# A change to a kernel

A Trainium2 kernel in raw Bass. Each change is traced through the code before it is run; then its result is given, and at the end why.

## The inputs

From the reference program:

~~~python
D_MODEL = 2048
BATCH = 1
SEQ = 256
DEPTH = 2
CHUNK = 64
Q_BLOCK = 128
HEAD_DIM = 128
N_HEADS = D_MODEL // HEAD_DIM
H_SB = N_HEADS // 3
H_FOX = N_HEADS // 3
H_DIFF = N_HEADS - H_SB - H_FOX
MIX_WIDTH = N_HEADS * HEAD_DIM
DIFF_HALF = HEAD_DIM // 2
N_IN = 3 * MIX_WIDTH + H_FOX
N_EXPERTS = 16
N_GROUPS = 4
EXPERTS_PER_GROUP = N_EXPERTS // N_GROUPS
TOP_K = 2
D_EXPERT = D_MODEL // 4
EPS = 1e-6
kernel_name = 'hybrid_diff_sb_fox_groupmoe_trunk'
_drawn_inputs = setup_inputs
def setup_inputs(seed: int = 0) -> dict:
    key = jax.random.key(seed)
    ks = jax.random.split(key, 24)
    f32 = jnp.float32
    nrm = lambda k, shape, sc: jax.random.normal(k, shape, f32) * sc
    gain = lambda k, shape: 1.0 + 0.02 * jax.random.normal(k, shape, f32)
    res_scale = (2.0 * DEPTH) ** -0.5
    return {
        'x': jax.random.normal(ks[0], (BATCH, SEQ, D_MODEL), f32),
        'attn_norm': gain(ks[1], (DEPTH, D_MODEL)),
        'w_in': nrm(ks[2], (DEPTH, D_MODEL, N_IN), D_MODEL ** -0.5),
        'b_forget': jax.random.uniform(ks[3], (DEPTH, H_FOX), f32, 1.0, 6.0),
        'qnorm_diff': gain(ks[4], (DEPTH, DIFF_HALF)),
        'knorm_diff': gain(ks[5], (DEPTH, DIFF_HALF)),
        'lam_q1': nrm(ks[6], (DEPTH, DIFF_HALF), 0.1),
        'lam_k1': nrm(ks[7], (DEPTH, DIFF_HALF), 0.1),
        'lam_q2': nrm(ks[8], (DEPTH, DIFF_HALF), 0.1),
        'lam_k2': nrm(ks[9], (DEPTH, DIFF_HALF), 0.1),
        'subln_diff': gain(ks[10], (DEPTH, HEAD_DIM)),
        'onorm_sb': gain(ks[11], (DEPTH, HEAD_DIM)),
        'qnorm_fox': gain(ks[12], (DEPTH, HEAD_DIM)),
        'knorm_fox': gain(ks[13], (DEPTH, HEAD_DIM)),
        'onorm_fox': gain(ks[14], (DEPTH, HEAD_DIM)),
        'w_out': nrm(ks[15], (DEPTH, MIX_WIDTH, D_MODEL), MIX_WIDTH ** -0.5 * res_scale),
        'ffn_norm': gain(ks[16], (DEPTH, D_MODEL)),
        'w_router': nrm(ks[17], (D_MODEL, N_EXPERTS), D_MODEL ** -0.5),
        'router_bias': nrm(ks[18], (N_EXPERTS,), 0.01),
        'w_gate': nrm(ks[19], (DEPTH, N_EXPERTS, D_MODEL, D_EXPERT), D_MODEL ** -0.5),
        'w_up': nrm(ks[20], (DEPTH, N_EXPERTS, D_MODEL, D_EXPERT), D_MODEL ** -0.5),
        'w_down': nrm(ks[21], (DEPTH, N_EXPERTS, D_EXPERT, D_MODEL), D_EXPERT ** -0.5 * res_scale),
    }
def setup_inputs(seed=0):
    import zlib
    import numpy as np
    out = dict(_drawn_inputs(seed))
    spreads = {}
    factors = {}
    for name, (base, spread) in spreads.items():
        noise = np.random.default_rng([zlib.crc32(name.encode()), seed]).standard_normal(out[name].shape)
        drawn = base * np.exp(spread * noise) if base else spread * noise
        out[name] = jnp.asarray(drawn.astype(out[name].dtype))
    for name, factor in factors.items():
        out[name] = (out[name] * factor).astype(out[name].dtype)
    return out
~~~

## The kernel

This version passes the check below. Parts that the changes do not touch are left out, as marked.

~~~python
from contextlib import ExitStack, contextmanager
import numpy as np
import concourse.bass as bass
from concourse import mybir
F32 = mybir.dt.float32
F32R = mybir.dt.float32r
I32 = mybir.dt.int32
U32 = mybir.dt.uint32
ALU = mybir.AluOpType
ACT = mybir.ActivationFunctionType
AX = mybir.AxisListType.X
P = 128
D, SEQ, DEPTH = 2048, 256, 2
NT = SEQ // P
NC = D // P
HD = 128
NH = D // HD
HB = HC = NH // 3
HA = NH - HB - HC
WIN = 3 * D
FPAD = HC + 1
NE, NG, F = 16, 4, D // 4
EG = NE // NG
EPS = 1e-6
SLOTS = P
BIG = 1e30
NOWHERE = 1048576.0
# ... lines 28 to 33 stand in the diff
NBLOCKS = (IN_UNITS + OUT_UNITS) // 4
RAW = 4
CUT = 4
QA, KA, VA = 0, HA * HD, 2 * HA * HD
QB, KB, VB = 3 * HA * HD, (3 * HA + HB) * HD, (3 * HA + 2 * HB) * HD
QC = 3 * (HA + HB) * HD
KC, VC = QC + HC * HD, QC + 2 * HC * HD
HEADS = [(g, i) for i in range(HA) for g in "abc" if i < {"a": HA, "b": HB, "c": HC}[g]]
QKV = {"a": (QA, KA, VA), "b": (QB, KB, VB), "c": (QC, KC, VC)}
MIX = {"a": 0, "b": HA, "c": HA + HB}
HALVES_A = 4 * HA
NORMS = HALVES_A + 2 * HC
SPAN = P + SEQ
# ... lines 47 to 55 left out
_at = 0
for _name, _n in (("ident", P), ("before", P), ("ones", P), ("before2", P), ("upto", P), ("after", P),
                  ("ndist", SPAN), ("causal", P), ("slot", P), ("token", NT), ("gcode", NT * NG),
                  ("ecode", NT * NE), ("rbias", NE)):
# ... lines 60 to 65 stand in the diff
    def put(name, v):
        t[:, CN[name][0]:CN[name][1]] = v
    put("ident", i == j)
    put("before", i < j)
# ... lines 70 to 73 left out
    q = np.concatenate([np.broadcast_to(i, (P, P)), np.broadcast_to(i + P, (P, SEQ))], 1)
    k = np.concatenate([np.arange(P), np.arange(SEQ)])[None, :]
# ... lines 76 to 99 left out
class Tally:
    def __init__(self, e, sems, start=None, counted=()):
# ... lines 102 to 110 left out
    def due(self, k, n=1):
        e = self.e
        self.n[k] = self.n.get(k, 0) + n
        if k in self.reg:
            if k not in self.base:
                self.base[k] = e.snap(self.reg[k])
            value = self.base[k] + self.n[k]
        else:
            a, b = FIXED[k]
            value = self.start.get(k, 0) + self.n[k] + self.layer * a
            if b:
                if "rounds" not in self.base:
                    self.base["rounds"] = e.snap(self.rounds)
                value = value + self.base["rounds"] * b
        return value
    def fence(self):
        self.e.sem_inc(self.sems["fence"], 1)
    def by(self, k, n):
        return self.due(k, n - self.n.get(k, 0))
    def ahead(self, k, n):
        value = self.due(k, n)
        self.n[k] -= n
        return value
# ... lines 134 to 140 left out
    def loop(self, cm):
        self.fence()
        self.settle()
        fixed = {k: n for k, n in self.n.items() if k not in self.reg}
        with cm as i:
            self.base.clear()
            yield i
            self.settle()
            now = {k: n for k, n in self.n.items() if k not in self.reg}
            assert all(n == fixed.get(k, 0) for k, n in now.items()), (fixed, now)
# ... lines 151 to 161 left out
    def one_round(self):
        e = self.e
        go = e.alloc_register("go")
        self.fence()
        e.reg_mov(go, 1)
        self.settle()
        with self.loop(e.While(lambda: e.snap(go))):
            before = dict(self.n)
            yield
            e.wait_ge(self.sems["again_ready"], self.due("again_ready"))
            self.fence()
            e.reg_mov(go, e.value_load(self.again, min_val=0, max_val=1))
            if self.tells:
                e.sem_inc(self.sems["again_read"], 1)
            for k in self.n:
                if k not in self.reg:
                    assert self.n[k] - before.get(k, 0) in (0, FIXED[k][1]), (k, self.n[k])
                    self.n[k] = before.get(k, 0)
            e.reg_add(self.rounds, self.rounds, 1)
def trunk(nc, x_in, in_units, forget_w, out_units, expert_units, norms, small_in, const_in, router_in,
          rows_dram, picks_dram, out):
    with ExitStack() as ctx:
# ... lines 184 to 187 left out
        bank = [ctx.enter_context(nc.psum_tensor(f"bank{i}", [P, COLS], F32)) for i in range(8)]
        x = sb("x", [P, NT, D])
        xh = sb("xh", [P, NC, SEQ], F32R)
        xl = sb("xl", [P, NC, SEQ], F32R)
        proj = sb("proj", [P, NT, WIN])
# ... lines 193 to 195 left out
        wh = sb("wh", [P, CUT, HALF], F32R)
        wl = sb("wl", [P, CUT, HALF], F32R)
# ... lines 198 to 201 left out
        actTh = sb("actTh", [P, F // P, SLOTS], F32R)
        actTl = sb("actTl", [P, F // P, SLOTS], F32R)
# ... lines 204 to 219 left out
        def table(at, width, form=None, **sizes):
# ... lines 221 to 226 left out
        slots = table(480, 4 * NE, "p (n k) -> p n k", k=4)
# ... lines 228 to 233 left out
        ident, after, upto = cst("ident"), cst("after"), cst("upto")
        before, ones = cst("before"), cst("ones")
# ... lines 236 to 240 left out
        gathered = [spare[:, b * D:(b + 1) * D] for b in range(2)]
        expert_out = [spare[:, (2 + b) * D:(3 + b) * D] for b in range(2)]
        picked = gathered + expert_out
        act_tmp = spare[:, 4 * D:4 * D + F]
        act_rec = spare[:, 4 * D + F:4 * D + 2 * F]
# ... lines 246 to 252 stand in the diff
        for i in range(2):
            S[f"gather_landed{i}"] = sem(f"gather_landed{i}")
            S[f"scattered{i}"] = sem(f"scattered{i}")
        def tally(e, start=None, counted=(), tells=True):
            t = Tally(e, S, start, counted)
# ... lines 258 to 261 left out
        def _(e):
# ... lines 263 to 267 left out
            def load(units, at):
                for j in range(RAW):
                    e.wait_ge(S["lo_ready"], t_.due("lo_ready", 2))
# ... lines 271 to 280 left out
            e.wait_ge(S["x_ready"], NT * (2 * DEPTH + 1))
# ... lines 282 to 285 left out
        def _(e):
            t_ = tally(e, start={"out_ready": 1},
                       counted=("xt_banked", "out_ready", "scattered0", "scattered1"))
            with t_.layers() as layer:
# ... lines 290 to 305 left out
                def gather(k):
                    e.indirect_dma_start(gathered[k % 2], None, rows_dram[:, :],
                                         bass.IndirectOffsetOnAxis(ap=tok_at[:, k % NE, :], axis=0),
                                         bounds_check=SEQ - 1, oob_is_err=False)\
                        .then_inc(S[f"gather_landed{k % 2}"], 16)
                def scatter(k):
                    e.wait_ge(S["out_ready"], t_.due("out_ready"))
                    t_.fence()
                    e.indirect_dma_start(picks_dram[:, :],
                                         bass.IndirectOffsetOnAxis(ap=put_at[:, k, :], axis=0),
                                         expert_out[k % 2], None,
                                         bounds_check=2 * SEQ - 1, oob_is_err=False)\
                        .then_inc(S[f"scattered{k % 2}"], 16)
                def freed(k):
                    e.wait_ge(S[f"scattered{k % 2}"], t_.due(f"scattered{k % 2}", 16))
                    t_.fence()
                    e.sem_inc(S["out_free"], 1)
                with t_.one_round():
                    e.wait_ge(S["tables_ready"], t_.due("tables_ready"))
# ... lines 325 to 343 stand in the diff
        @block.scalar
        def _(e):
            act_ = nc.scalar.activation
            t_ = tally(e, start={"block_out": 2}, counted=(
                "cut_free", "raw_landed0", "raw_landed1", "raw_landed2", "raw_landed3",
                "xt_banked", "act_banked", "out_free", "act_done"))
            def cut(h):
                if h % 2 == 0:
                    e.wait_ge(S[f"raw_landed{h // 2 % RAW}"], t_.due(f"raw_landed{h // 2 % RAW}", 16))
                e.wait_ge(S["cut_free"], t_.due("cut_free"))
                act_(wh[:, h % CUT, :], raw[:, h // 2 % RAW, h % 2 * HALF:(h % 2 + 1) * HALF], ACT.Copy)\
                    .then_inc(S["hi_ready"], 1)
            def root(n):
                e.wait_ge(S["log_ready"], t_.due("log_ready"))
                act_(stat[:, 1, :, 0:n], stat[:, 0, :, 0:n], ACT.Ln).then_inc(S["act_done"], 1)
                e.wait_ge(S["act_done"], t_.due("act_done"))
                act_(stat[:, 1, :, 0:n], stat[:, 1, :, 0:n], ACT.Exp, scale=-0.5).then_inc(S["root_ready"], 1)
            def norm_rows():
# ... lines 362 to 364 left out
                for g in range(NC // 2):
                    e.wait_ge(S["t_banked"], t_.due("t_banked"))
                    act_(xh[:, 2 * g:2 * g + 2, :], bank[4 + g % 4][:, :].rearrange("p (c n) -> p c n", c=2),
                         ACT.Copy).then_inc(S["t_hi"], 1)
            e.wait_ge(S["start_landed"], 32)
            act_(rth[:, :, :], router_raw, ACT.Copy).then_inc(S["router_ready"], 1)
            e.wait_ge(S["router_ready"], 2)
            e.wait_ge(S["x_landed"], 16 * NT)
            with t_.layers():
# ... lines 374 to 376 left out
                act_(fch[:, :, :], fcr[:, :, :], ACT.Copy).then_inc(S["f_hi"], 1)
                e.wait_ge(S["lam_dots"], t_.due("lam_dots"))
                act_(lam[:, 0:2], lam[:, 0:2], ACT.Exp).then_inc(S["lam_exp"], 1)
                e.wait_ge(S["f_ready"], t_.due("f_ready"))
                act_(logf[:, 1, :, :], logf[:, 1, :, :], ACT.Exp).then_inc(S["act_done"], 1)
                e.wait_ge(S["act_done"], t_.due("act_done"))
                act_(logf[:, 1, :, :], logf[:, 1, :, :], ACT.Ln, bias=1.0).then_inc(S["f_log"], 1)
# ... lines 384 to 386 left out
                e.wait_ge(S["block_out"], t_.due("block_out", IN_UNITS // 4))
# ... lines 388 to 399 left out
                act_(ndcT[:, :], bank[6][0:HC, 0:SEQ], ACT.Copy, scale=-1.0).then_inc(S["dT_ready"], 1)
                def query(i):
                    g, _ = HEADS[i]
                    e.wait_ge(S["q_banked"], t_.by("q_banked", i + 1))
                    scale = {"a": sml("gqa"), "b": float(HD) ** -0.5, "c": sml("gqc")}[g]
                    act_(qkT[:, i % 2, 0, :], bank[4][:, 0:SEQ], ACT.Copy, scale=scale)\
                        .then_inc(S["qT_ready"], 1)
                def scores(i):
                    g, _ = HEADS[i]
                    b = i % 2
                    if g == "b":
# ... lines 411 to 413 left out
                        act_(score[:, b, 0, :], bank[2 * b][:, 0:SPAN], ACT.Copy).then_inc(S["z_ready"], 1)
                        e.wait_ge(S["nabs_ready"], t_.due("nabs_ready"))
                        act_(score[:, b, 1, :], score[:, b, 1, :], ACT.Exp).then_inc(S["act_done"], 1)
# ... lines 417 to 428 left out
                def turned(i):
                    g, _ = HEADS[i]
                    b = i % 2
                    if g == "b":
                        e.wait_ge(S["sum_ready"], t_.due("sum_ready"))
                        act_(score[:, b, 1, :], score[:, b, 1, :], ACT.Exp).then_inc(S["a_ready"], 1)
                        return
                    e.wait_ge(S["m_banked"], t_.by("m_banked", i + 1))
                    act_(wT[:, b, :], bank[6][:, 0:SPAN], ACT.Copy).then_inc(S["wT_ready"], 1)
                def output(i):
# ... lines 439 to 442 left out
                    at = (MIX[g] + h) * HD
                    for t in range(NT):
                        scale = soft[:, i % 3, 3, 2 * t:2 * t + 1] if g == "c" else 1.0
                        last = act_(rows[:, t, at:at + HD], bank[7][:, t * HD:(t + 1) * HD], ACT.Copy,
                                    scale=scale)
# ... lines 448 to 459 left out
                for t in range(NT):
                    act_(proj[:, t, 0:D], rows[:, t, :], ACT.Square).then_inc(S["sq_ready"], 1)
                root(NH)
                for g in range(NC // 2):
                    e.wait_ge(S["t_banked"], t_.due("t_banked"))
                    for c in (2 * g, 2 * g + 1):
                        gain = sml("goa" if c < HA else "gob" if c < HA + HB else "goc")
                        last = act_(xh[:, c, :], bank[4 + g % 4][:, c % 2 * SEQ:(c % 2 + 1) * SEQ], ACT.Copy,
                                    scale=gain)
                    last.then_inc(S["t_hi"], 1)
                with t_.loop(e.Fori(0, OUT_UNITS // RAW)):
                    for h in range(2 * RAW):
                        cut(h)
                e.wait_ge(S["x_ready"], t_.due("x_ready", NT))
                norm_rows()
# ... lines 475 to 517 stand in the diff
                mm(out, xh[:, at, tok], rl, start=False, stop=False)
                return mm(out, xl[:, at, tok], rh, start=False, stop=stop)
            def turn_rows():
                for g in range(NC // 2):
                    if g >= 4:
                        e.wait_ge(S["t_lo"], t_.due("t_lo"))
                    for c in range(2):
                        for t in range(NT):
                            at = (2 * c + t) * P
                            last = e.transpose(bank[4 + g % 4][:, at:at + P],
# ... lines 528 to 530 left out
            def blocks():
                for b in range(2):
                    e.wait_ge(S["block_out"], t_.due("block_out"))
                    for h in range(2 * RAW):
                        e.wait_ge(S["lo_ready"], t_.due("lo_ready"))
# ... lines 536 to 541 left out
                        last.then_inc(S["cut_free"], 1)
            def turn(i):
                g, h = HEADS[i]
                for k, done in enumerate(("q_banked", "k_banked")):
                    at = QKV[g][k] + h * HD
# ... lines 547 to 589 left out
            def output(i):
                g, h = HEADS[i]
                b = i % 2
                at = QKV[g][2] + h * HD
# ... lines 594 to 597 left out
                if i:
                    e.wait_ge(S["o_ready"], t_.due("o_ready"))
                mm(bank[7][:, 0:HD], wT[:, b, 0:P], proj[:, 0, at:at + HD], start=True, stop=True)
                for u in range(NT):
# ... lines 602 to 646 stand in the diff
            with t_.layers():
                e.wait_ge(S["rows_ready"], t_.due("rows_ready", NT))
                turn_rows()
                e.wait_ge(S["f_lo"], t_.due("f_lo"))
                for t in range(NT):
                    for c in range(NC):
                        last = three(bank[4][:, t * 8:t * 8 + FPAD], c, slice(t * P, (t + 1) * P),
                                     fch[:, c, :], fcl[:, c, :], c == 0, c == NC - 1)
                last.then_inc(S["f_banked"], 1)
                with t_.loop(e.Fori(0, IN_UNITS // RAW // 2)):
# ... lines 657 to 696 left out
                for t in range(NT):
                    last = mm(bank[5][:, NT * NE:(NT + 1) * NE], ones, route[:, 7, t, :],
                              start=(t == 0), stop=(t == NT - 1))
                last.then_inc(S["rank_banked"], 1)
                with t_.one_round():
                    for k in range(NE):
                        e.wait_ge(S["chosen_ready"], t_.due("chosen_ready"))
                        for t in range(NT):
                            last = mm(bank[6][:, 4 * k:4 * k + 4], chosen[:, k % 2, t, :], info[:, t, k, :],
# ... lines 706 to 716 stand in the diff
            t_ = tally(e, start={"cut_free": CUT, "block_out": 2}, tells=False,
                       counted=("hi_ready", "xt_hi", "sig_exp", "act_hi", "act_banked", "dve_done"))
            def cut(h):
                e.wait_ge(S["hi_ready"], t_.due("hi_ready"))
                v.tensor_tensor(wl[:, h % CUT, :], raw[:, h // 2 % RAW, h % 2 * HALF:(h % 2 + 1) * HALF],
                                wh[:, h % CUT, :].bitcast(F32), ALU.subtract).then_inc(S["lo_ready"], 1)
            def blocks(n, empty):
                def one(behind):
                    for h in range(2 * RAW):
                        cut(h)
# ... lines 727 to 729 left out
                with t_.loop(e.Fori(0, n // 2 - 1)) as i:
# ... lines 731 to 733 left out
                e.wait_ge(S["cut_free"], t_.due("cut_free", 2 * RAW * n))
                empty(n - 1, 1)
                e.wait_ge(S["block_out"], t_.due("block_out", n))
            def refine(n, scale):
# ... lines 738 to 743 left out
                v.tensor_tensor(r, y, y, ALU.mult).then_inc(S["dve_done"], 1)
                e.wait_ge(S["dve_done"], t_.due("dve_done"))
                v.tensor_tensor(r, r, ms, ALU.mult).then_inc(S["dve_done"], 1)
                e.wait_ge(S["dve_done"], t_.due("dve_done"))
                v.tensor_scalar(r, r, -0.5, 1.5, ALU.mult, ALU.add).then_inc(S["dve_done"], 1)
                e.wait_ge(S["dve_done"], t_.due("dve_done"))
                v.tensor_tensor(r, r, y, ALU.mult).then_inc(S["dve_done"], 1)
                e.wait_ge(S["dve_done"], t_.due("dve_done"))
            def norm_rows():
# ... lines 753 to 764 left out
                for g in range(NC // 2):
                    e.wait_ge(S["t_hi"], t_.due("t_hi"))
                    k = slice(2 * g, 2 * g + 2)
                    v.tensor_tensor(xl[:, k, :], bank[4 + g % 4][:, :].rearrange("p (c n) -> p c n", c=2),
                                    xh[:, k, :].bitcast(F32), ALU.subtract).then_inc(S["t_lo"], 1)
# ... lines 770 to 779 left out
            e.sem_inc(S["lo_ready"], 2 * RAW)
            e.sem_inc(S["block_out"], 2)
            e.sem_inc(S["x_ready"], NT)
            e.sem_inc(S["again_read"], 4)
            e.sem_inc(S["out_ready"], 1)
            e.sem_inc(S["out_free"], 2)
            with t_.layers():
# ... lines 787 to 796 left out
                for k in range(2):
                    ins = v.tensor_tensor_reduce(out=scratch, in0=vec[:, 2 * k, :], in1=vec[:, 2 * k + 1, :],
                                                 scale=1.0, scalar=0.0, op0=ALU.mult, op1=ALU.add,
# ... lines 800 to 805 left out
                v.tensor_tensor(lam[:, 2:3], lam[:, 0:1], lam[:, 1:2], ALU.subtract).then_inc(S["dve_done"], 1)
# ... lines 807 to 810 left out
                for t in range(NT):
                    ins = v.tensor_tensor(logf[:, 0, t, :], bank[4][:, t * 8:t * 8 + HC], sml("bf"), ALU.add)
# ... lines 813 to 832 left out
                for t in range(NT):
                    e.wait_ge(S["sq_ready"], t_.due("sq_ready"))
                    ins = v.tensor_reduce(stat[:, 0, t, HALVES_A:NORMS],
# ... lines 836 to 840 left out
                for t in range(NT):
                    scaled_heads(proj[:, t, 0:HALVES_A * 64], stat[:, 2, t, 0:HALVES_A], HALVES_A)
                    ins = scaled_heads(proj[:, t, QC:QC + 2 * HC * HD], stat[:, 2, t, HALVES_A:NORMS], 2 * HC)
# ... lines 844 to 850 left out
                def scores(i):
# ... lines 852 to 864 left out
                        v.tensor_tensor(z, w, z, ALU.subtract).then_inc(S["dve_done"], 1)
# ... lines 866 to 872 left out
                    if g == "a":
                        slope = 2.0 ** (-8.0 * (h + 1) / HA)
                        for k in range(2):
                            ins = v.scalar_tensor_tensor(out=score[:, b, k, :], in0=cst("ndist"), scalar=slope,
                                                         in1=bank[2 * b + k][:, 0:SPAN], op0=ALU.mult, op1=ALU.add)
                    else:
# ... lines 879 to 882 left out
                        ins = v.scalar_tensor_tensor(out=s[:, 2 * P:SPAN], in0=lg[:, 2 * P:SPAN],
# ... lines 884 to 887 left out
                    for t, r in enumerate(ROWS):
                        ins = v.tensor_reduce(soft[:, m, 0, 2 * t:2 * t + ns], score[:, b, 0:ns, r], AX, ALU.max)
# ... lines 890 to 903 left out
                    for t, r in enumerate(ROWS):
                        ins = v.tensor_scalar(score[:, b, 1, r], score[:, b, 1, r],
# ... lines 906 to 908 left out
                    for t, r in enumerate(ROWS):
                        ins = v.scalar_tensor_tensor(out=score[:, b, 0, r], in0=score[:, b, 0, r],
# ... lines 911 to 935 left out
                for t in range(NT):
                    e.wait_ge(S["sq_ready"], t_.due("sq_ready"))
                    ins = v.tensor_reduce(stat[:, 0, t, 0:NH],
# ... lines 939 to 953 left out
                def to_x(j, b):
# ... lines 955 to 957 left out
                    last.then_inc(S["block_out"], 1)
# ... lines 959 to 966 left out
                v.tensor_scalar(R(0), R(0), 1.0, None, ALU.add).then_inc(S["dve_done"], 1)
                e.wait_ge(S["dve_done"], t_.due("dve_done"))
                v.reciprocal(R(0), R(0)).then_inc(S["dve_done"], 1)
# ... lines 970 to 976 left out
                v.tensor_tensor(pairs[:, :, 5:6], m[:, :, 2:3], m[:, :, 3:4], ALU.add).then_inc(S["dve_done"], 1)
                e.wait_ge(S["dve_done"], t_.due("dve_done"))
                v.tensor_reduce(few[:, 0, :], pairs[:, :, :], AX, ALU.max).then_inc(S["dve_done"], 1)
                e.wait_ge(S["dve_done"], t_.due("dve_done"))
                by = lambda k: few[:, k, :].rearrange("p (t g) -> p t g", t=NT)
                v.tensor_reduce(few[:, 1, 0:NT], by(0), AX, ALU.max).then_inc(S["dve_done"], 1)
                e.wait_ge(S["dve_done"], t_.due("dve_done"))
                v.tensor_tensor(by(2), by(0), over(few[:, 1, 0:NT], NG), ALU.is_ge).then_inc(S["dve_done"], 1)
                e.wait_ge(S["dve_done"], t_.due("dve_done"))
                v.tensor_tensor(few[:, 2, :], few[:, 2, :], cst("gcode"), ALU.mult).then_inc(S["dve_done"], 1)
                e.wait_ge(S["dve_done"], t_.due("dve_done"))
                v.tensor_reduce(few[:, 3, 0:NT], by(2), AX, ALU.max).then_inc(S["dve_done"], 1)
                e.wait_ge(S["dve_done"], t_.due("dve_done"))
                v.tensor_tensor(by(2), by(2), over(few[:, 3, 0:NT], NG), ALU.is_equal).then_inc(S["dve_done"], 1)
                e.wait_ge(S["dve_done"], t_.due("dve_done"))
                v.tensor_scalar(few[:, 2, :], few[:, 2, :], BIG, -BIG, ALU.mult, ALU.add).then_inc(S["dve_done"], 1)
                e.wait_ge(S["dve_done"], t_.due("dve_done"))
                v.tensor_tensor(G(2), G(1), over(few[:, 2, :], EG), ALU.add).then_inc(S["dve_done"], 1)
                e.wait_ge(S["dve_done"], t_.due("dve_done"))
                ecode = cst("ecode").rearrange("p (t n) -> p t n", t=NT)
                for k in (4, 5):
                    v.tensor_reduce(few[:, 4, 0:NT], R(2), AX, ALU.max).then_inc(S["dve_done"], 1)
                    e.wait_ge(S["dve_done"], t_.due("dve_done"))
                    v.tensor_tensor(R(3), R(2), over(few[:, 4, 0:NT], NE), ALU.is_ge).then_inc(S["dve_done"], 1)
                    e.wait_ge(S["dve_done"], t_.due("dve_done"))
                    v.tensor_tensor(R(3), R(3), ecode, ALU.mult).then_inc(S["dve_done"], 1)
                    e.wait_ge(S["dve_done"], t_.due("dve_done"))
                    v.tensor_reduce(few[:, 5, 0:NT], R(3), AX, ALU.max).then_inc(S["dve_done"], 1)
                    e.wait_ge(S["dve_done"], t_.due("dve_done"))
                    v.tensor_tensor(R(k), R(3), over(few[:, 5, 0:NT], NE), ALU.is_equal).then_inc(S["dve_done"], 1)
                    e.wait_ge(S["dve_done"], t_.due("dve_done"))
                    if k == 4:
                        v.scalar_tensor_tensor(out=R(2), in0=R(4), scalar=-2.0 * BIG, in1=R(2),
                                               op0=ALU.mult, op1=ALU.add).then_inc(S["dve_done"], 1)
# ... lines 1011 to 1013 left out
                v.tensor_tensor(R(6), R(0), R(7), ALU.mult).then_inc(S["dve_done"], 1)
                e.wait_ge(S["dve_done"], t_.due("dve_done"))
                v.tensor_reduce(few[:, 4, 0:NT], R(6), AX, ALU.add).then_inc(S["dve_done"], 1)
                e.wait_ge(S["dve_done"], t_.due("dve_done"))
                v.reciprocal(few[:, 5, 0:NT], few[:, 4, 0:NT]).then_inc(S["dve_done"], 1)
# ... lines 1019 to 1021 left out
                v.scalar_tensor_tensor(out=info[:, :, :, 1], in0=R(5), scalar=float(SEQ), in1=token,
                                       op0=ALU.mult, op1=ALU.add)
                v.tensor_copy(info[:, :, :, 3], token)
                v.tensor_tensor(info[:, :, :, 2], R(6), over(few[:, 5, 0:NT], NE), ALU.mult)\
# ... lines 1026 to 1028 left out
                v.scalar_tensor_tensor(out=R(3),
                                       in0=bank[5][:, 0:NT * NE].rearrange("p (t n) -> p t n", t=NT),
                                       scalar=1.0, in1=R(7), op0=ALU.add, op1=ALU.mult).then_inc(S["dve_done"], 1)
                e.wait_ge(S["dve_done"], t_.due("dve_done"))
# ... lines 1033 to 1063 stand in the diff
                    e.wait_ge(S["dve_done"], t_.due("dve_done"))
                    v.tensor_reduce(more[0:1, 0:1], left[0:1, :], AX, ALU.max).then_inc(S["dve_done"], 1)
                    e.wait_ge(S["dve_done"], t_.due("dve_done"))
                    v.tensor_scalar(again[0:1, 0:1], more[0:1, 0:1], 0.0, None, ALU.is_gt)\
# ... lines 1068 to 1076 left out
                    v.tensor_copy(slots[:, :, :], bank[6][:, 0:4 * NE].rearrange("p (n k) -> p n k", k=4))\
                        .then_inc(S["dve_done"], 1)
                    e.wait_ge(S["dve_done"], t_.due("dve_done"))
                    v.tensor_scalar(pick[:, 0, :], slots[:, :, 0], 0.0, NOWHERE, ALU.is_equal, ALU.mult)\
                        .then_inc(S["dve_done"], 1)
                    e.wait_ge(S["dve_done"], t_.due("dve_done"))
                    for k, at in ((0, tok_at), (1, put_at)):
                        v.scalar_tensor_tensor(out=at[:, :, 0], in0=slots[:, :, k], scalar=-1.0,
# ... lines 1085 to 1094 stand in the diff
                        ins = v.tensor_tensor(x[:, t, :], x[:, t, :], picked[k * NT + t], ALU.add)
                    ins.then_inc(S["dve_done"], 1)
                    e.wait_ge(S["dve_done"], t_.due("dve_done"))
                e.sem_inc(S["x_ready"], NT)
_INS = ("x", "in_units", "forget_w", "out_units", "expert_units", "norms", "small", "const", "router")
def kernel(x, attn_norm, w_in, b_forget, qnorm_diff, knorm_diff, lam_q1, lam_k1, lam_q2, lam_k2,
           subln_diff, onorm_sb, qnorm_fox, knorm_fox, onorm_fox, w_out, ffn_norm,
           w_router, router_bias, w_gate, w_up, w_down):
    import math
    import concourse.bacc as bacc
    from concourse.bass_utils import run_bass_kernel_spmd as run
    x, w_in, w_out, w_gate, w_up, w_down = (np.asarray(a) for a in (x, w_in, w_out, w_gate, w_up, w_down))
    w_router = np.asarray(w_router)
    def by_columns(w):
# ... lines 1109 to 1115 stand in the diff
    def put(name, a):
        small[:, :, SM[name][0]:SM[name][1]] = a
    for name, a, times in (("gqa", qnorm_diff, 2), ("gka", knorm_diff, 2), ("gqc", qnorm_fox, 1),
                           ("gkc", knorm_fox, 1), ("goa", subln_diff, 1), ("gob", onorm_sb, 1),
                           ("goc", onorm_fox, 1)):
        put(name, np.tile(np.asarray(a), (1, times))[:, :, None])
    put("bf", np.asarray(b_forget)[:, None, :])
    put("lam", np.concatenate([np.asarray(a) for a in (lam_q1, lam_k1, lam_q2, lam_k2)], 1)[:, None, :])
    init = np.array([0.8 - 0.6 * math.exp(-0.3 * k) for k in range(DEPTH)])
# ... lines 1125 to 1143 left out
~~~

## The check

Each version is built for the chip and then run in the instruction-level simulator with its race detector on. The run must end, and the outputs must be finite and agree with the reference within bounds. A version can fail by a data race, a semaphore race, a deadlock, NaN or inf, wrong values, a read of memory that it has not written, or a refusal by the build. The simulator fills memory that was never written with NaN and refuses most reads of bytes that still belong to an earlier tile.

## Change 1, to the kernel above

~~~diff
--- before.py
+++ after.py
@@ -28,6 +28,7 @@
 COLS = 512
 UNIT = 4 * COLS
 HALF = UNIT // 2
+PART = 2 * D * F // (P * UNIT)
 IN_UNITS = WIN * D // (P * UNIT)
 OUT_UNITS = D * D // (P * UNIT)
 EXP_UNITS = 3 * D * F // (P * UNIT)
@@ -60,6 +61,12 @@
     CN[_name] = (_at, _at + _n)
     _at += _n
 CONST = _at
+TURN = {False: {PART + 1: 0, PART + 3: 1, PART + 5: 2, PART + 7: 3}, True: {1: 0, 3: 1, 5: 2, 7: 3}}
+TURNED = {f: {h + CUT + 1: g for h, g in at.items()} for f, at in TURN.items()}
+SILU = PART + CUT - 1
+GATED = CUT - 1
+ACT_TURN = GATED + 1
+STORE = {2 * PART + CUT - 1: 0, 2 * PART + CUT + 1: 1, 2 * PART + CUT + 2: 2, 2 * PART + CUT + 3: 3}
 def shape_constants():
     t = np.zeros((P, CONST), np.float32)
     i, j = np.arange(P)[:, None], np.arange(P)[None, :]
@@ -246,7 +253,7 @@
         act = spare[:, 4 * D + 2 * F:4 * D + 3 * F]
         S = {n: sem(n) for n in (
             "start_landed x_landed out_stored router_ready hi_ready lo_ready cut_free block_out "
-            "xt_banked xt_hi xt_lo sig_exp act_ready act_banked act_hi act_lo out_ready out_free "
+            "xt_banked xt_hi xt_lo sig_exp act_ready act_banked act_hi act_lo silu_ready out_ready out_free "
             "act_done dve_done fence").split() + [k for k in FIXED if k not in ("cut_free", "block_out")]}
         for i in range(RAW):
             S[f"raw_landed{i}"] = sem(f"raw_landed{i}")
@@ -325,19 +332,16 @@
                     t_.fence()
                     gather(0)
                     gather(1)
-                    for k in range(NE):
-                        e.wait_ge(S["xt_banked"], t_.due("xt_banked", 4))
-                        t_.fence()
-                        if k + 2 <= NE:
+                    for k in range(NE + 2):
+                        if k < NE:
+                            e.wait_ge(S["xt_banked"], t_.due("xt_banked", 4))
+                            t_.fence()
+                        if k + 2 < NE:
                             gather(k + 2)
-                        if k >= 1:
-                            if k >= 2:
-                                freed(k - 2)
-                            scatter(k - 1)
-                    e.wait_ge(S["xt_banked"], t_.due("xt_banked", 4))
-                    t_.fence()
-                    freed(NE - 2)
-                    scatter(NE - 1)
+                        if k >= 3:
+                            freed(k - 3)
+                        if k >= 2:
+                            scatter(k - 2)
                     freed(NE - 1)
                 for k in range(2 * NT):
                     e.dma_start(picked[k], picks_dram[k * P:(k + 1) * P, :]).then_inc(S["picks_landed"], 16)
@@ -475,43 +479,52 @@
                 e.wait_ge(S["r_banked"], t_.due("r_banked"))
                 act_(route[:, 0, :, :], bank[4][:, 0:NT * NE].rearrange("p (t n) -> p t n", t=NT), ACT.Exp,
                      scale=-1.0).then_inc(S["r_exp"], 1)
-                def rows_hi(b):
+                def rows_hi(b, g):
+                    e.wait_ge(S["xt_banked"], t_.due("xt_banked"))
+                    act_(xh[:, 4 * g:4 * g + 4, b * P:(b + 1) * P],
+                         bank[6 + g % 2][:, :].rearrange("p (c n) -> p c n", c=4), ACT.Copy)\
+                        .then_inc(S["xt_hi"], 1)
+                def act_hi():
+                    e.wait_ge(S["act_banked"], t_.due("act_banked"))
+                    act_(actTh[:, :, :], bank[6][:, :].rearrange("p (c n) -> p c n", c=4), ACT.Copy)\
+                        .then_inc(S["act_hi"], 1)
+                def store(b, k):
+                    if k == 0:
+                        e.wait_ge(S["out_free"], t_.due("out_free"))
+                    ins = act_(expert_out[b][:, k * COLS:(k + 1) * COLS], bank[2 + k][:, :], ACT.Copy)
+                    if k == 3:
+                        ins.then_inc(S["out_ready"], 1)
+                def step(b, first=False, last=False):
+                    for h in range((2 if first else 3) * PART):
+                        cut(h)
+                        if h == PART and not first:
+                            act_hi()
+                        if h == SILU:
+                            act_(act_tmp, bank[0][:, :], ACT.Exp, scale=-1.0).then_inc(S["sig_exp"], 1)
+                        if h in TURNED[first] and not last:
+                            rows_hi(1 - b, TURNED[first][h])
+                        if h in STORE and not first:
+                            store(1 - b, STORE[h])
+                with t_.one_round():
                     for g in range(4):
-                        e.wait_ge(S["xt_banked"], t_.due("xt_banked"))
-                        act_(xh[:, 4 * g:4 * g + 4, b * P:(b + 1) * P],
-                             bank[6 + g % 2][:, :].rearrange("p (c n) -> p c n", c=4), ACT.Copy)\
-                            .then_inc(S["xt_hi"], 1)
-                def store(b):
-                    e.wait_ge(S["out_free"], t_.due("out_free"))
+                        rows_hi(0, g)
+                    step(0, first=True)
+                    with t_.loop(e.Fori(0, NE // 2 - 1)):
+                        step(1)
+                        step(0)
+                    step(1, last=True)
+                    for h in range(PART):
+                        cut(h)
+                        if h == 0:
+                            act_hi()
+                    e.wait_ge(S["cut_free"], t_.ahead("cut_free", CUT))
                     for k in range(4):
-                        last = act_(expert_out[b][:, k * COLS:(k + 1) * COLS], bank[2 + k][:, :], ACT.Copy)
-                    last.then_inc(S["out_ready"], 1)
-                def expert(b, first=False):
-                    for h in range(2 * EXP_UNITS):
-                        cut(h)
-                        if h == 3 and not first:
-                            store(1 - b)
-                        if h == 11:
-                            act_(act_tmp, bank[0][:, :], ACT.Exp, scale=-1.0).then_inc(S["sig_exp"], 1)
-                            rows_hi(1 - b)
-                        if h == 19:
-                            e.wait_ge(S["act_banked"], t_.due("act_banked"))
-                            act_(actTh[:, :, :], bank[6][:, :].rearrange("p (c n) -> p c n", c=4), ACT.Copy)\
-                                .then_inc(S["act_hi"], 1)
-                with t_.one_round():
-                    rows_hi(0)
-                    expert(0, first=True)
-                    expert(1)
-                    with t_.loop(e.Fori(0, NE // 2 - 1)):
-                        expert(0)
-                        expert(1)
-                    e.wait_ge(S["cut_free"], t_.ahead("cut_free", CUT))
-                    store(1)
+                        store(1, k)
         @block.tensor
         def _(e):
             mm = nc.tensor.matmul
             t_ = tally(e, start={"lo_ready": 2 * RAW},
-                       counted=("lo_ready", "block_out", "xt_lo", "act_ready", "act_lo", "out_ready",
+                       counted=("lo_ready", "block_out", "xt_lo", "act_ready", "act_lo", "out_ready", "silu_ready",
                                 "gather_landed0", "gather_landed1"))
             def three(out, at, tok, rh, rl, start, stop):
                 mm(out, xh[:, at, tok], rh, start=start, stop=False)
@@ -602,45 +615,55 @@
                     last = mm(bank[7][:, HD:2 * HD], wT[:, b, (1 + u) * P:(2 + u) * P],
                               proj[:, u, at:at + HD], start=(u == 0), stop=(u == 1))
                 last.then_inc(S["o_banked"], 1)
-            def turn_gathered(b):
-                e.wait_ge(S[f"gather_landed{b}"], t_.due(f"gather_landed{b}", 16))
-                for g in range(4):
-                    if g >= 2:
-                        e.wait_ge(S["xt_lo"], t_.due("xt_lo"))
-                    for c in range(4):
-                        at = (4 * g + c) * P
-                        last = e.transpose(bank[6 + g % 2][:, c * P:(c + 1) * P],
-                                           gathered[b][:, at:at + P], ident)
-                    last.then_inc(S["xt_banked"], 1)
-            def expert(b):
-                tok = slice(b * P, (b + 1) * P)
-                for m in range(2):
-                    for h in range(8):
-                        e.wait_ge(S["lo_ready"], t_.due("lo_ready"))
-                        for c in range(2):
-                            k = slice(c * COLS, (c + 1) * COLS)
-                            last = three(bank[m][:, :], 2 * h + c, tok, wh[:, h % CUT, k],
-                                         wl[:, h % CUT, k], h + c == 0, h == 7 and c == 1)
-                        last.then_inc(S["cut_free"], 1)
-                    if m == 0:
-                        turn_gathered(1 - b)
+            def turn_gathered(b, g):
+                if g == 0:
+                    e.wait_ge(S[f"gather_landed{b}"], t_.due(f"gather_landed{b}", 16))
+                if g >= 2:
+                    e.wait_ge(S["xt_lo"], t_.due("xt_lo"))
+                for c in range(4):
+                    at = (4 * g + c) * P
+                    last = e.transpose(bank[6 + g % 2][:, c * P:(c + 1) * P], gathered[b][:, at:at + P], ident)
+                last.then_inc(S["xt_banked"], 1)
+            def turn_act():
                 e.wait_ge(S["act_ready"], t_.due("act_ready"))
-                e.wait_ge(S["xt_lo"], t_.due("xt_lo", 2))
                 for k in range(F // P):
                     last = e.transpose(bank[6][:, k * P:(k + 1) * P], act[:, k * P:(k + 1) * P], ident)
                 last.then_inc(S["act_banked"], 1)
-                e.wait_ge(S["out_ready"], t_.due("out_ready"))
-                e.wait_ge(S["act_lo"], t_.due("act_lo"))
-                for h in range(8):
-                    e.wait_ge(S["lo_ready"], t_.due("lo_ready"))
-                    k = h // 2
-                    for c in range(2):
-                        r = slice(c * COLS, (c + 1) * COLS)
-                        o = bank[2 + 2 * (h % 2) + c][:, :]
-                        mm(o, actTh[:, k, :], wh[:, h % CUT, r], start=(k == 0), stop=False)
-                        mm(o, actTh[:, k, :], wl[:, h % CUT, r], start=False, stop=False)
-                        last = mm(o, actTl[:, k, :], wh[:, h % CUT, r], start=False, stop=(k == 3))
-                    last.then_inc(S["cut_free"], 1)
+            def up_half(b, m, h):
+                e.wait_ge(S["lo_ready"], t_.due("lo_ready"))
+                for c in range(2):
+                    k = slice(c * COLS, (c + 1) * COLS)
+                    last = three(bank[m][:, :], 2 * h + c, slice(b * P, (b + 1) * P), wh[:, h % CUT, k],
+                                 wl[:, h % CUT, k], h + c == 0, h == PART - 1 and c == 1)
+                last.then_inc(S["cut_free"], 1)
+            def down_half(h):
+                if h == 0:
+                    e.wait_ge(S["out_ready"], t_.due("out_ready"))
+                    e.wait_ge(S["act_lo"], t_.due("act_lo"))
+                e.wait_ge(S["lo_ready"], t_.due("lo_ready"))
+                k = h // 2
+                for c in range(2):
+                    r = slice(c * COLS, (c + 1) * COLS)
+                    o = bank[2 + 2 * (h % 2) + c][:, :]
+                    mm(o, actTh[:, k, :], wh[:, h % CUT, r], start=(k == 0), stop=False)
+                    mm(o, actTh[:, k, :], wl[:, h % CUT, r], start=False, stop=False)
+                    last = mm(o, actTl[:, k, :], wh[:, h % CUT, r], start=False, stop=(k == 3))
+                last.then_inc(S["cut_free"], 1)
+            def step(b, first=False, last=False):
+                e.wait_ge(S["xt_lo"], t_.due("xt_lo", 2))
+                if not first:
+                    e.wait_ge(S["silu_ready"], t_.due("silu_ready"))
+                for h in range((2 if first else 3) * PART):
+                    if h < PART:
+                        up_half(b, 0, h)
+                    elif h < 2 * PART and not first:
+                        down_half(h - PART)
+                    else:
+                        up_half(b, 1, h % PART)
+                    if h == ACT_TURN and not first:
+                        turn_act()
+                    if h in TURN[first] and not last:
+                        turn_gathered(1 - b, TURN[first][h])
             e.sem_inc(S["cut_free"], CUT)
             e.wait_ge(S["start_landed"], 32)
             e.wait_ge(S["router_ready"], 2)
@@ -706,11 +729,17 @@
                                       start=(t == 0), stop=(t == NT - 1))
                         last.then_inc(S["slot_banked"], 1)
                     e.wait_ge(S["tables_ready"], t_.due("tables_ready"))
-                    turn_gathered(0)
-                    e.wait_ge(S["xt_lo"], t_.due("xt_lo", 2))
-                    with t_.loop(e.Fori(0, NE // 2)):
-                        expert(0)
-                        expert(1)
+                    for g in range(4):
+                        turn_gathered(0, g)
+                    step(0, first=True)
+                    with t_.loop(e.Fori(0, NE // 2 - 1)):
+                        step(1)
+                        step(0)
+                    step(1, last=True)
+                    e.wait_ge(S["silu_ready"], t_.due("silu_ready"))
+                    turn_act()
+                    for h in range(PART):
+                        down_half(h)
         @block.vector
         def _(e):
             v = nc.vector
@@ -1033,31 +1062,40 @@
                 v.tensor_copy(left[:, :], bank[5][:, NT * NE:(NT + 1) * NE])
                 v.tensor_scalar(R(3), R(3), -1.0, None, ALU.add).then_inc(S["dve_done"], 1)
                 e.wait_ge(S["dve_done"], t_.due("dve_done"))
-                def rows_lo(b):
-                    for g in range(4):
-                        e.wait_ge(S["xt_hi"], t_.due("xt_hi"))
-                        k, n = slice(4 * g, 4 * g + 4), slice(b * P, (b + 1) * P)
-                        v.tensor_tensor(xl[:, k, n], bank[6 + g % 2][:, :].rearrange("p (c n) -> p c n", c=4),
-                                        xh[:, k, n].bitcast(F32), ALU.subtract).then_inc(S["xt_lo"], 1)
-                def expert(b, k):
-                    for h in range(2 * EXP_UNITS):
+                def rows_lo(b, g):
+                    e.wait_ge(S["xt_hi"], t_.due("xt_hi"))
+                    k, n = slice(4 * g, 4 * g + 4), slice(b * P, (b + 1) * P)
+                    v.tensor_tensor(xl[:, k, n], bank[6 + g % 2][:, :].rearrange("p (c n) -> p c n", c=4),
+                                    xh[:, k, n].bitcast(F32), ALU.subtract).then_inc(S["xt_lo"], 1)
+                def gated(k):
+                    v.scalar_tensor_tensor(out=act, in0=act_tmp, scalar=slots[:, bass.ds(k, 1), 2:3]
+                                           .rearrange("p a b -> p (a b)"), in1=bank[1][:, :],
+                                           op0=ALU.mult, op1=ALU.mult).then_inc(S["act_ready"], 1)
+                def act_lo():
+                    e.wait_ge(S["act_hi"], t_.due("act_hi"))
+                    v.tensor_tensor(actTl[:, :, :], bank[6][:, :].rearrange("p (c n) -> p c n", c=4),
+                                    actTh[:, :, :].bitcast(F32), ALU.subtract).then_inc(S["act_lo"], 1)
+                def step(b, k, first=False, last=False):
+                    for h in range((2 if first else 3) * PART):
                         cut(h)
-                        if h == 11:
+                        if h == GATED and not first:
+                            gated(k - 1)
+                        if h == PART and not first:
+                            act_lo()
+                        if h == SILU + 1:
                             e.wait_ge(S["sig_exp"], t_.due("sig_exp"))
                             v.tensor_scalar(act_tmp, act_tmp, 1.0, None, ALU.add).then_inc(S["dve_done"], 1)
+                        if h == SILU + 2:
                             e.wait_ge(S["dve_done"], t_.due("dve_done"))
-                            v.reciprocal(act_rec, act_tmp).then_inc(S["dve_done"], 1)
+                            v.reciprocal(act_rec[:, 0:F // 2], act_tmp[:, 0:F // 2])
+                        if h == SILU + 3:
+                            v.reciprocal(act_rec[:, F // 2:F], act_tmp[:, F // 2:F]).then_inc(S["dve_done"], 1)
+                        if h == SILU + 4:
                             e.wait_ge(S["dve_done"], t_.due("dve_done"))
-                            v.tensor_tensor(act_tmp, bank[0][:, :], act_rec, ALU.mult).then_inc(S["dve_done"], 1)
-                            e.wait_ge(S["dve_done"], t_.due("dve_done"))
-                            rows_lo(1 - b)
-                        if h == 19:
-                            v.scalar_tensor_tensor(out=act, in0=act_tmp, scalar=slots[:, bass.ds(k, 1), 2:3]
-                                                   .rearrange("p a b -> p (a b)"), in1=bank[1][:, :],
-                                                   op0=ALU.mult, op1=ALU.mult).then_inc(S["act_ready"], 1)
-                            e.wait_ge(S["act_hi"], t_.due("act_hi"))
-                            v.tensor_tensor(actTl[:, :, :], bank[6][:, :].rearrange("p (c n) -> p c n", c=4),
-                                            actTh[:, :, :].bitcast(F32), ALU.subtract).then_inc(S["act_lo"], 1)
+                            v.tensor_tensor(act_tmp, bank[0][:, :], act_rec, ALU.mult)\
+                                .then_inc(S["silu_ready"], 1)
+                        if h in TURNED[first] and not last:
+                            rows_lo(1 - b, TURNED[first][h])
                 with t_.one_round():
                     e.wait_ge(S["again_read"], t_.due("again_read", 4))
                     v.tensor_scalar(left[:, :], left[:, :], -float(SLOTS), None, ALU.add).then_inc(S["dve_done"], 1)
@@ -1085,10 +1123,18 @@
                                                in1=pick[:, 0, :], op0=ALU.add, op1=ALU.add)
                     v.tensor_scalar(R(3), R(3), -float(SLOTS), None, ALU.add).then_inc(S["tables_ready"], 1)
                     e.wait_ge(S["tables_ready"], t_.due("tables_ready"))
-                    rows_lo(0)
-                    with t_.loop(e.Fori(0, NE // 2)) as i:
-                        expert(0, i * 2)
-                        expert(1, i * 2 + 1)
+                    for g in range(4):
+                        rows_lo(0, g)
+                    step(0, 0, first=True)
+                    with t_.loop(e.Fori(0, NE // 2 - 1)) as i:
+                        step(1, i * 2 + 1)
+                        step(0, i * 2 + 2)
+                    step(1, NE - 1, last=True)
+                    gated(NE - 1)
+                    for h in range(PART):
+                        cut(h)
+                        if h == 0:
+                            act_lo()
                 e.wait_ge(S["picks_landed"], t_.due("picks_landed", 32 * NT))
                 for k in range(2):
                     for t in range(NT):
@@ -1109,7 +1155,11 @@
         lead, n = w.shape[:-2], w.shape[-1] // COLS
         w = w.reshape(-1, D // (4 * P), 4, P, n, COLS)
         return np.ascontiguousarray(w.transpose(0, 4, 1, 3, 2, 5)).reshape(*lead, n * (D // (4 * P)), P, UNIT)
-    experts = np.concatenate([by_columns(w_gate), by_columns(w_up), w_down.reshape(DEPTH, NE, F // P, P, UNIT)], 2)
+    gate, up, down = by_columns(w_gate), by_columns(w_up), w_down.reshape(DEPTH, NE, F // P, P, UNIT)
+    order = [gate[:, 0], up[:, 0]]
+    for k in range(1, NE):
+        order += [gate[:, k], down[:, k - 1], up[:, k]]
+    experts = np.concatenate(order + [down[:, NE - 1]], 1)
     forget = w_in[:, :, WIN:].reshape(DEPTH, NC, P, HC).transpose(0, 2, 1, 3)
     forget = np.concatenate([forget, np.zeros((DEPTH, P, NC, FPAD - HC), np.float32)], 3)
     small = np.zeros((DEPTH, P, SMALL), np.float32)
~~~

### Trace

1. Hunks, in order.
 - `PART = 2*2048*512/(128*2048) = 8` is added.
 - Tables: `TURN[False]={9:0,11:1,13:2,15:3}`, `TURN[True]={1:0,3:1,5:2,7:3}`, `TURNED[False]={14:0,16:1,18:2,20:3}`, `TURNED[True]={6:0,8:1,10:2,12:3}`, `SILU=11`, `GATED=3`, `ACT_TURN=4`, `STORE={19:0,21:1,22:2,23:3}`.
 - Semaphore `silu_ready` is new.
 - gpsimd: gather, freed and scatter are rescheduled over `range(NE + 2)`.
 - scalar: `rows_hi`, `act_hi` and `store` go piecewise, using xh, actTh, expert_out and banks 0, 2-7.
 - tensor: the down product of expert k-1 runs inside the step of expert k, using banks 0-7, and `silu_ready` is counted.
 - tensor round body: a first step of 16 halves, 15 steps of 24, then 8 down halves.
 - vector: silu is split, and `gated` and `act_lo` are moved; the round tail is new.
 - host: `experts` is reordered.

2. Stream order. Halves on PE: 16 + 15*24 + 8 = 384, and 16 experts * 24 = 384. The host gives gate0, up0, then gate k, down k-1, up k, then down 15. PE takes gate at 0-7, down at 8-15 and up at 16-23, so the contents and total agree.

3. Ring rule, used below. Scalar `cut(h)` waits `cut_free`, which starts at `CUT` = 4, so it has seen PE half h-4 finish. Vector `cut(h)` waits `hi_ready` of that same cut, so vector also knows only half h-4.

4. gpsimd counts. `xt_banked` is waited 16 times by 4. PE turns 4 at the start and 4 in each of 15 non-last steps, 64 in all. Gathers are 2 + 14 = 16. Scatters are k=2..17, giving 0..15. Freed covers 0..14 in the loop and 15 after it. Could slot 0 stall? Scalar's store of expert 2 in step 3 at h=19 needs freed(0), which follows `xt_banked` set 3 (step 2, h=15). It comes before scatter(1), so no cycle appears.

5. Is a gathered buffer overwritten early? gather(k+2) follows the fourth increment of set k, whose last transpose has finished reading `gathered[k % 2]`. That wait closes it.

6. Bank 6 is used by `turn_act` and by turns 0 and 2. In a middle step, `turn_act` fills it after half 4, and `act_hi` and `act_lo` read it at h=8. PE's `down_half(0)` at h=8 waits `act_lo`, before turn 0 after half 9. Turn 2 after half 13 waits one `xt_lo`. Bank 7 turn 3 waits the second, and the next step's start waits the other two. Four are produced, four consumed, and both banks are protected.

7. Could turn 2 deadlock? PE after half 13 needs `rows_lo` 0, issued by vector after cut(14). cut(14) needs only PE half 10, and `rows_hi` 0 needs turn 0, already issued after half 9. Turn 3 after 15 needs rows 1 after cut(16), which needs half 12. First step: turn 2 after half 5 needs rows 0 after cut(6), which needs half 2. All proceed.

8. Stores. Banks 2-5 finish with halves 14 and 15. Scalar stores from h=19, having seen half 15. PE's next `down_half(0)` waits `out_ready`, incremented at k=3. The seed of 1 covers the first down product, and 16 waits meet 16 products. At the end `ahead("cut_free", CUT)` covers all eight down halves. The accumulation banks are safe.

9. Bank 0. The exp at h=11 has seen half 7. The silu multiply is at h=15. PE waits `silu_ready` before the next gate half: 15 step waits plus one in the tail match 16 increments. The wait protects PE's overwrite, but vector itself never waits on `silu_ready`.

10. Does the same-engine read of `act_tmp` in `gated` have an order? In a 24-half step the multiply at h=15 precedes cut(16), whose `lo_ready` leads to PE half 16, `cut_free`, scalar cut(20) and vector's wait there. That closes ordinary steps. In the first step nothing follows cut(15) and the multiply. Vector next waits for cuts 0-3 of step 1, whose newest proof is PE half 15, which needed only `lo_ready` of cut(15), issued before the multiply. Thus no completion wait covers multiply to `gated(0)`; four other Vector instructions lie between. The Trainium skill's Vector page says one intervening operation removed the measured stale read, so on the chip this may be harmless; how the detector treats it is uncertain.

11. Bank 1 in the usual place. `gated(k - 1)` at h=3 follows cut(3), which proves PE half -1, that is half 23 of the previous step (half 15 after the first). Its matmul carries the increment after the whole up product. So `gated` in a step reads a finished bank 1, with no half to spare. PE's later up half waits behind `act_ready` at h=4, closing the overwrite.

12. The tail. Vector runs:
 `step(1, NE - 1, last=True)`
 `gated(NE - 1)`
 `for h in range(PART): cut(h)`
 Does anything stand in for cuts 0-3 here? The final wait before `gated` is cut(23), which proves PE half 19. The up product into bank 1 occupies halves 16-23, with `stop` at 23. `last=True` removes only `rows_lo`; it adds no wait. `gated` has no wait of its own, and its operands include `in1=bank[1][:, :]`.

13. Can PE be finished anyway? Half 23 on PE waits `lo_ready` of cut(23), the vector instruction immediately ahead of `gated`. So half 23 cannot even begin until cut(23) completes, and halves 20-22 need not be over. Vector goes straight from cut(23) to reading all of bank 1, while PE writes six accumulating matmuls for each of two chunks in half 23. PE's later wait on `act_ready` comes after that writing and orders nothing before the read. The Trainium skill's PSUM page says TensorE writing and VectorE reading one bank and quadrant together is a collision, not arbitrated by hardware.

14. Remaining tail places. Scalar's cut(0) then `act_hi` waits `act_banked`, which PE gives after `act_ready`; vector supplies it without blocking, so no deadlock arises. `act_tmp` in the last step is covered as in step 10. xh and xl slot 1-b is rewritten from h=14 only after the previous step's half 23, so those writes are ordered.

15. Weighing. The tail read of bank 1 is unordered on every schedule and happens in the first layer's first round; the partial sum would also give wrong values for expert 15, but the detector meets the access first. The `act_tmp` read after the first step is a weaker candidate of the same class. Forecast: a data race, vector `gated(NE - 1)` against PE's last up halves on bank 1.

Verdict before the run: it fails with a data race (chance of passing: 3 in 100).

### Result

The version failed with a data race.

~~~text
RaceCondition: Single-core race (core 0)
READ(proj) without proper synchronization with prior op WRITE(proj) which is DVE instruction #499, but this READ is only synchronized with DVE instructions through #498.
Prior Instruction I-6036 : DVE TensorTensor wait:S[dve_done]>=R[DVE_tmp_6033] out=[dt.float32@proj_set+8192:[[12288, 128], [1, 512]]] in=[dt.float32@bank0_set:[[512, 128], [1, 512]], dt.float32@proj_set+8704:[[12288, 128], [1, 512]]] op=AluOpType.mult  update:S[silu_ready]++1
Current Instruction I-6065 : DVE TensorScalarPtr out=[dt.float32@proj_set+9216:[[12288, 128], [1, 512]]] in=[dt.float32@proj_set+8192:[[12288, 128], [1, 512]], dt.float32@qkT_set:R[DVE_tmp_6074][[1024, 128], [1, 1]], dt.float32@bank1_set:[[512, 128], [1, 512]]] op0=AluOpType.mult reverse0=False op1=AluOpType.mult reverse1=False apply_transpose=False is_tensor_scalar_addr=False is_scalar_tensor_tensor=True is_tensor_tensor_scan=False negate_second_output=False  update:S[act_ready]++1
~~~

## Trying a fix

Step 10: prior I-6036, DVE #499, writes `act_tmp` (`proj_set+8192`) and raises `silu_ready`; current I-6065, `gated`, reads it, synchronized through #498 only. `gated` must wait for `silu_ready`. Steps 12 and 13's tail read of bank 1 moves behind cut(3), with `act_hi` moved likewise.

~~~diff
--- before.py
+++ after.py
@@ -516,5 +516,5 @@
                     for h in range(PART):
                         cut(h)
-                        if h == 0:
+                        if h == GATED:
                             act_hi()
                     e.wait_ge(S["cut_free"], t_.ahead("cut_free", CUT))
@@ -745,5 +745,6 @@
             v = nc.vector
             t_ = tally(e, start={"cut_free": CUT, "block_out": 2}, tells=False,
-                       counted=("hi_ready", "xt_hi", "sig_exp", "act_hi", "act_banked", "dve_done"))
+                       counted=("hi_ready", "xt_hi", "sig_exp", "act_hi", "act_banked", "dve_done",
+                                "silu_ready"))
             def cut(h):
                 e.wait_ge(S["hi_ready"], t_.due("hi_ready"))
@@ -1069,4 +1070,5 @@
                                     xh[:, k, n].bitcast(F32), ALU.subtract).then_inc(S["xt_lo"], 1)
                 def gated(k):
+                    e.wait_ge(S["silu_ready"], t_.due("silu_ready"))
                     v.scalar_tensor_tensor(out=act, in0=act_tmp, scalar=slots[:, bass.ds(k, 1), 2:3]
                                            .rearrange("p a b -> p (a b)"), in1=bank[1][:, :],
@@ -1131,8 +1133,8 @@
                         step(0, i * 2 + 2)
                     step(1, NE - 1, last=True)
-                    gated(NE - 1)
                     for h in range(PART):
                         cut(h)
-                        if h == 0:
+                        if h == GATED:
+                            gated(NE - 1)
                             act_lo()
                 e.wait_ge(S["picks_landed"], t_.due("picks_landed", 32 * NT))
~~~

Sixteen `gated` waits meet sixteen `silu_ready` increments, so the vector count balances. In the tail, cut(3) proves PE half 23 and hence a finished bank 1. Scalar must reach cut(3) before `act_hi`, or vector and scalar would block each other; it needs only half 23, while cut(4) needs `down_half(0)`, after `act_lo`. The extra vector register and left-out loader lines are small risks, so a pass is likely. Chance of passing: 88 in 100.

The patched version passed the check.

The pass confirms that the `silu_ready` wait closes the reported read and that no other fault shows on the simulated path; the patched version was not run on a chip. It cures the fault. For a multiply in a 24-half step the wait repeats an order already proven. The tail gives up issuing `gated(NE - 1)` ahead of cuts 0 to 3 and `act_hi` ahead of cuts 1 to 3. No run tested the tail hunks alone, so they rest on the code.

## Why change 1 failed

The rule comes from the message: a same-engine read needs a proven completion of the write. Before the change, a `dve_done` wait followed the silu multiply at once. The change took that wait away and left the proof to the later cuts, which the short first step lacks.

The tail needs its own rule: a read of bank 1 needs proof of the last up half. Before the change `gated`'s operation stood after cut(19), which proved half 15, the last up half of that order.

For a chip, the Trainium skill's VectorE page measured that one intervening Vector operation removes the stale read. Four stand between here, so for this pair likely only the checker objects. The tail read is different: nothing holds PE off bank 1 while Vector reads it.

The trace in hindsight. The outcome was right, but the forecast in step 15 chose another pair. Step 10 had traced the reported one; step 15 demoted it.
Step 13, "six accumulating matmuls for each of two chunks": `three` issues three per chunk, six per half.
Step 15, "Forecast: a data race, vector `gated(NE - 1)`": the reported read is not that one. `gated(0)` comes fifteen experts before the tail, so the run stopped before the tail read. As a forecast of what the checker would report, "a weaker candidate" is therefore wrong too.
The result settles step 10's doubt about the detector: four intervening operations give no ordering.
The tail fault of steps 12 and 13 stands in the code, not run to a report: cut(23) proves only half 19. The patched version lacks it: `gated(NE - 1)` follows tail cut(3), which proves half 23. `act_hi` moves to `GATED` so that Scalar supplies cuts 1 to 3 first.

To carry over. When a change separates a Vector write from its Vector read and relies on a semaphore loop through other engines, check every path to the read, the shortened first step and the tail included: the proof seen before the read must come from the write itself, from a Vector compute instruction issued after it, or from an explicit drain.
